# A change to a kernel

A Trainium2 kernel in raw Bass. Each change is traced through the code before it is run; then its result is given, and at the end why.

## The inputs

From the reference program:

~~~python
D_MODEL = 1024
BATCH = 1
SEQ = 512
DEPTH = 1
DEC_BATCH = 1
DEC_SEQ = 64
PAST_LEN = 512
CHUNK = 64
SB_HEAD_DIM = 64
SB_HEADS = D_MODEL // 128
SB_WIDTH = SB_HEADS * SB_HEAD_DIM
SB_QBLOCK = 128
LRU_WIDTH = D_MODEL // 2
LRU_BLOCKS = 8
LRU_BLOCK_DIM = LRU_WIDTH // LRU_BLOCKS
LRU_C = 8.0
CONV_W = 4
SSM_INNER = D_MODEL // 2
SSM_HEAD_DIM = 64
SSM_HEADS = SSM_INNER // SSM_HEAD_DIM
SSM_GROUPS = 2
SSM_HPG = SSM_HEADS // SSM_GROUPS
SSM_STATE = 128
SSM_CONV_DIM = SSM_INNER + 2 * SSM_GROUPS * SSM_STATE
MIX_WIDTH = SB_WIDTH + LRU_WIDTH + SSM_INNER
N_BRANCH = 3
IN_SPLITS = (SB_WIDTH, 2 * SB_WIDTH, 3 * SB_WIDTH,
             3 * SB_WIDTH + LRU_WIDTH, 3 * SB_WIDTH + 2 * LRU_WIDTH,
             3 * SB_WIDTH + 2 * LRU_WIDTH + SSM_INNER,
             3 * SB_WIDTH + 2 * LRU_WIDTH + SSM_INNER + SSM_CONV_DIM)
IN_PROJ_WIDTH = IN_SPLITS[-1] + SSM_HEADS
N_EXPERT_GROUPS = 4
EXPERTS_PER_GROUP = 8
N_EXPERTS = N_EXPERT_GROUPS * EXPERTS_PER_GROUP
~~~

The reference program's inputs, by name, type and shape:

~~~text
x_prompt: float32 [1, 512, 1024]
x_sample: float32 [1, 64, 1024]
cache_sb_k: float32 [1, 1, 512, 8, 64]
cache_sb_v: float32 [1, 1, 512, 8, 64]
state_lru_conv: float32 [1, 1, 3, 512]
state_lru_h: float32 [1, 1, 512]
state_ssm_conv: float32 [1, 1, 3, 1024]
state_ssm_h: float32 [1, 1, 8, 64, 128]
g_mix: float32 [1, 1024]
w_in: float32 [1, 1024, 4104]
w_gate: float32 [1, 1024, 3072]
b_gate: float32 [1, 3072]
w_branch_out: float32 [1, 1536, 1024]
w_out: float32 [1, 1024, 1024]
lru_conv_w: float32 [1, 4, 512]
lru_conv_b: float32 [1, 512]
lru_w_a: float32 [1, 8, 64, 64]
lru_b_a: float32 [1, 512]
lru_w_x: float32 [1, 8, 64, 64]
lru_b_x: float32 [1, 512]
lru_lambda: float32 [1, 512]
ssm_conv_w: float32 [1, 4, 1024]
ssm_conv_b: float32 [1, 1024]
ssm_dt_bias: float32 [1, 8]
ssm_a_log: float32 [1, 8]
ssm_d: float32 [1, 8]
ssm_norm_g: float32 [1, 512]
g_ffn: float32 [1, 1024]
w_router_group: float32 [1, 1024, 4]
b_router_group: float32 [1, 4]
w_router_expert: float32 [1, 1024, 32]
b_router_expert: float32 [1, 32]
w_expert_gate: float32 [1, 32, 1024, 512]
w_expert_up: float32 [1, 32, 1024, 512]
w_expert_down: float32 [1, 32, 512, 1024]
g_final: float32 [1024]
~~~

## The kernel

This version passes the check below. Parts that the changes do not touch are left out, as marked.

~~~python
from contextlib import ExitStack
import concourse.bass as bass
from concourse import mybir
F32 = mybir.dt.float32
F32R = mybir.dt.float32r
I32 = mybir.dt.int32
U32 = mybir.dt.uint32
ALU = mybir.AluOpType
ACT = mybir.ActivationFunctionType
AXX = mybir.AxisListType.X
P = 128
D = 1024
# ... lines 13 to 16 left out
HALF = T // 2
KD = D // P
# ... lines 19 to 21 left out
HD = 64
PAIRS = HEADS // 2
KB = SEQ // P
# ... lines 25 to 33 left out
SAMP = SEQ + GAP
# ... lines 35 to 43 left out
DE = D // 2
# ... lines 45 to 68 left out
for _b in range(3):
    for _c in range(KD):
        UNITS += [("gate", _b * D + _c * P)]
# ... lines 72 to 77 left out
UIX = {u: i for i, u in enumerate(UNITS)}
# ... lines 79 to 97 left out
for _b in range(3):
    for _c in range(KD):
        for _h in range(2):
            ITEMS += [("g", _c, _h, UIX[("gate", _b * D + _c * P)], 0, _b),
# ... lines 102 to 107 left out
for _i, _it in enumerate(ITEMS):
    IDX[(_it[0],) + _it[1:3] + _it[5:]] = _i
FIRST_OF, LAST_OF = {}, {}
for _i, _it in enumerate(ITEMS):
# ... lines 112 to 115 left out
SLOT, BEFORE, ARRIVAL = {}, {}, {}
# ... lines 117 to 135 left out
SPLIT_AT = {u: max(0, FIRST_OF[u] - AHEAD) for u, v in enumerate(UNITS) if v[0] != "branch" or v[1] > 0}
# ... lines 137 to 140 left out
SPLIT_NO = {u: n for n, u in enumerate(SPLITS)}
# ... lines 142 to 198 left out
for _i, _s in enumerate((26, 28)):
    job(MIX1 + _s, "mix_split", 1, _i)
for _t, _s in enumerate((34, 40, 48, 56, 63)):
# ... lines 202 to 219 left out
def trunk_and_experts(nc, a, o):
    ctx = ExitStack()
    with ctx:
        def sb(name, shape, dt=F32):
            return ctx.enter_context(nc.sbuf_tensor(name, shape, dt))
        def ps(name, shape):
            return ctx.enter_context(nc.psum_tensor(name, shape, F32))
# ... lines 227 to 278 left out
        def pair_r(s, part, k):
            v = ring_r if s < NSLOT else early_r
            s %= NSLOT
            return v[:, 2 * s + part:2 * s + part + 3:2, k, :]
# ... lines 283 to 351 left out
        w_u = at(wexp_off + 8192, 2 * KD, DE)
        w_d = at(wexp_off + 16384, 2 * (DE // P), D)
# ... lines 354 to 382 left out
        rank, first, expert, blk_no, place, col, side, is_over, div = (at(take(2 * NT), 2, NT) for _ in range(9))
# ... lines 384 to 388 left out
        xg = at(take(D), D)
        xT = at(take(D), KD, P)
        hidT = at(take(DE), DE // P, P)
        gate_t = at(take(DE), DE)
        hid = at(take(DE), DE)
        y_off = take(D)
        w_g = [at(wexp_off, 2 * KD, DE), at(take(2 * KD * DE), 2 * KD, DE)]
        assert cut[0] <= front
        y_high = region("y_high", y_off, D)
        y_rest = region("y_rest", g_ffn_off, D)
        over_high = region("over_high", u2_off, D)
        over_rest = region("over_rest", u2_off + D, D)
        over_hot = region("over_hot", u2T_off + D, NT * P)
        square = [at(wexp_off + 16384 + 512 * i, 512) for i in range(2 * NT)]
        col_weight = at(merged_off + D + 2 * NT * P + 2 * NT * NPC, 2 * NT, NPC)
        cs = [small]
        def tiny(*dims):
            n = 1
            for d in dims:
                n *= d
            cs[0] += n
            assert cs[0] <= small + SMALL
            return at(cs[0] - n, *dims)
        w_dt_h = tiny(KD * 8)
        ssq = tiny(8)
        rstd = tiny(8)
        sp_x, sp_e, sp_u, sp_l, sp_m, sp_p = (tiny(44) for _ in range(6))
        dt_sb = sp_x[:, 0:40].rearrange("p (t h) -> p t h", t=NT)
        a_exp = tiny(8)
        dA = tiny(NT, 8)
        ls4 = tiny(WT)
        ls4n = tiny(WT)
        acs = tiny(8)
        ea = tiny(8)
        cd = tiny(8)
        ssy = tiny(2)
        rsy = tiny(2)
        ss2 = tiny(8)
        rs2 = tiny(8)
        w_r = tiny(KD, 36)
        w_dt_hr = region("w_dt_high_r", small, KD * 8).rearrange("p (k n) -> p k n", k=KD)
        w_dt_rr = region("w_dt_rest_r", w_dt_off, KD * 8).rearrange("p (k n) -> p k n", k=KD)
        w_sel = tiny(2, NT)
        ss3 = tiny(2, NT)
        rs3 = tiny(8)
        rev = tiny(NE)
        iota_f = tiny(NE)
        tok_id = tiny(NT).bitcast(I32)
        iota_i = tiny(NE).bitcast(I32)
        tok_f = tiny(NT)
        tab = tiny(NPC).bitcast(I32)
        slot_tok = tiny(NPC)
        slot_weight = tiny(NPC)
        weight_now = tiny(1)
        idx_now = tiny(1).bitcast(I32)
        over_total = tiny(1).bitcast(I32)
        over_expert = tiny(OVB).bitcast(I32)
        assert cs[0] <= small + SMALL
        pj = ps("pj", [P, 2, 512])
        za = ps("za", [P, 2, 512])
        zb = ps("zb", [P, 2, 512])
        zz = [za, zb]
        oa = ps("oa", [P, 512])
        ms = ps("ms", [P, 512])
        def add_bank(k):
            return (pj, zb)[k % NBANK // 2][:, k % 2, :]
        u2d = nc.dram_tensor("u2d", (T, D), F32, kind="Internal").ap()
        names = """
            route_ps route_in routed mix_high mix_rest vp_in consts gmix_in ut_u ut_h high_r rest_r wdt_r
            gb_zero par_in bc_in kp_in par_up ssq_r var_r std_r xn_r pe_par xt_ps ut_r pj_full pj_act pj_dve
            kp_ps kp_r ko_ps ko_r dt_ps dt_raw dt_r z_r nab_r ln_e l_r sp_r zw_r s_sum w_r_ o_r o_out q_zero
            masked conv_c silu_t silu_r turn_ps turn_r lruw_in lruw_z lru_ps lru_tr lru_ac lru_gt lru_m2
            lru_mu lru_h ob_r hs_ps hs_r td_r dec_ps acs_r d_r ea_r em_r e_r m_r xdt_r xdd_r tz_r mix_ps
            hcd_r h_r y0_r y1_r y2_r yg_r ssy_r vy_r sy_r yn_r yt_ps oc_r so_ps so_r so_out v_out tl_out
            tl_ps tl_r gm_r gains_in u2_r u2t_ps u2t_r lg_ps lg_r ids_r fexp_in fexp_r idx_r idx_seen xg_in
            xt2_ps xt2_a xt2_d wu_in wd_in gate_done up_done gate_th gate_mul hid_r hidt_ps hidt_r down_a
            down_b yh_r yl_r hot_r sc_ps sc_r over_ps over_r fin_r fin_out dve_c pool_c sp_dve sp_act lru_pool side_dma""".split()
        S = {n: sem(n) for n in names}
        x_in = [sem(f"x_in{t}") for t in range(NT)]
        wg_in = [sem(f"wg_in{s}") for s in range(2)]
# ... lines 469 to 474 stand in the diff
            return S["pj_act"] if e == 0 else S["pj_dve"], v
        def wait_drained(eng, n):
            s, v = drained(n)
            eng.wait_ge(s, v)
        def rows(ap, lo, n):
            return ap.rearrange("l (r p) -> (l r) p", p=P)[lo:lo + n, :]
        def att_view(buf, u):
            kind, hp, kb = ATT[u]
            if kind == "p":
                return buf[:, :, 0:SEQ - kb * P]
            return buf[0:P if kb < KB else DEC, 0, :]
        def mix_part(br, i):
            if br == 1:
                return slice(2 * i, 2 * i + 2), slice(0, T)
            return slice(0, WT), slice(TT[i][0], TT[i][0] + TT[i][1])
        def tw_cols(t):
            o0, n = TT[t]
            lo = o0 if t < NT - 1 else SAMP
            return lo, n
        block = ctx.enter_context(nc.Block())
        @block.sync
        def _(sp):
            def reload_x(t):
                o0, n = TT[t]
                src = a["x_prompt"][0, o0:o0 + n, :] if t < NT - 1 else a["x_sample"][0]
                sp.dma_start(h[0:n, t, :], src).then_inc(x_in[t], 16)
            for t, (o0, n) in enumerate(TT):
                src = a["x_prompt"][0, o0:o0 + n, :] if t < NT - 1 else a["x_sample"][0]
                sp.dma_start(x0[0:n, t, :], src).then_inc(x_in[t], 16)
            for u, unit in enumerate(UNITS):
                if u == 4:
                    sp.dma_start(kp_raw, a["cache_sb_k"][0, 0].rearrange("(b p) h d -> p b (h d)", p=P)
                                 ).then_inc(S["kp_in"], 16)
                if u == 8:
                    sp.dma_start(vp_sb, a["cache_sb_v"][0, 0].rearrange("(b p) h d -> p b (h d)", p=P)
                                 ).then_inc(S["vp_in"], 16)
                if BEFORE[u] is not None:
                    sp.wait_ge(S["pj_full"], LAST_OF[BEFORE[u]] + 1)
                if u == OUT_EARLY:
                    sp.wait_ge(S["mix_rest"], 2 + NT)
                    sp.wait_ge(S["pj_full"], MIX1 + 8 * KD)
                    sp.wait_ge(S["so_out"], 32)
                    sp.wait_ge(S["tl_out"], 16 * 6)
                if u == OUTU + 2:
                    sp.wait_ge(S["pj_full"], IDX[("g", KD - 1, 1, 2)] + 1)
                    reload_x(0)
                if unit[0] == "branch":
                    src = a["w_branch_out"][0, unit[1] * W:(unit[1] + 1) * W, 256 * unit[2]:256 * unit[2] + 256]
                    dst = (raw4 if unit[1] else ring4)[SLOT[u]]
                else:
                    w = a[{"in": "w_in", "gate": "w_gate", "out": "w_out"}[unit[0]]]
                    src = w[0, :, unit[1]:unit[1] + P]
                    dst = raw[SLOT[u]]
                sp.dma_start(dst, src.rearrange("(k p) n -> p k n", p=P)).then_inc(unit_in[SLOT[u]], 16)
            for t in range(1, NT):
# ... lines 530 to 544 stand in the diff
            sp.wait_ge(S["so_out"], 32)
            sp.wait_ge(S["tl_out"], 16 * 6)
            load("gate", None, 0, EPAIRS)
            sp.wait_ge(S["pj_full"], NITEM)
            for s in range(2):
                sp.wait_ge(u2_out[s], 16 * ((NT + 1 - s) // 2))
            load("up", None, 0, EPAIRS)
            load("down", None, 0, EPAIRS)
            sp.wait_ge(S["xg_in"], 16)
            load("gate", None, 1, 1 + EPAIRS, 1)
            with sp.Fori(0, EPAIRS // 2 - 1) as ii:
                for turn in range(2):
                    i = 2 * ii + turn
                    load("gate", i + 2, i + 2, i + 2 + EPAIRS, turn)
                    load("up", i + 1, i + 1, i + 1 + EPAIRS)
                    load("down", i + 1, i + 1, i + 1 + EPAIRS)
            last = EPAIRS - 1
            load("up", last, last, last + EPAIRS)
            load("down", last, last, last + EPAIRS)
            sp.wait_ge(S["routed"], 2)
            total = sp.value_load(over_total[0:1, 0:1], min_val=0, max_val=OVB)
            with ExitStack() as more:
                for j in range(OPAIRS):
                    more.enter_context(sp.If(total > j))
                    ids = [sp.value_load(over_expert[0:1, c:c + 1], min_val=0, max_val=NE - 1)
                           for c in (j, j + OPAIRS)]
                    load("gate", EPAIRS + j, *ids, turn=(EPAIRS + j) % 2)
                    load("up", EPAIRS + j, *ids)
                    load("down", EPAIRS + j, *ids)
            for t, (o0, n) in enumerate(TT):
                sp.wait_ge(S["fin_r"], t + 1)
                dst = o["y_p"][0, o0:o0 + n, :] if t < NT - 1 else o["y_s"][0]
                sp.dma_start(dst, h[0:n, t, :]).then_inc(S["fin_out"], 16)
            sp.wait_ge(S["fin_out"], 16 * NT)
            for name, n in (("v_out", 2), ("tl_out", 6), ("so_out", 2)):
                sp.wait_ge(S[name], 16 * n)
            for s in range(2):
                sp.wait_ge(ko_out[s], 16 * ((NT + 1 - s) // 2))
                sp.wait_ge(u2_out[s], 16 * ((NT + 1 - s) // 2))
        @block.tensor
        def _(pe):
            def gain_turn():
                pe.wait_ge(S["gmix_in"], 16)
                pe.transpose(ms[:, 0:KD], st_a[0:KD, :], ident[0:KD, 0:KD]).then_inc(S["pe_par"], 1)
            def params(_):
                pe.wait_ge(S["consts"], 7)
                pe.wait_ge(S["par_in"], 16 * (len(PAR_ROWS) + 2))
                pe.wait_ge(S["par_up"], 1)
                pe.transpose(ms[:, 0:NPAR], st_a[0:NPAR, :], ident[0:NPAR, 0:NPAR])
                pe.transpose(oa[:, 0:NST], st_b[0:NST, :], ident[0:NST, 0:NST]).then_inc(S["pe_par"], 1)
            def x_turn(t):
                n = TT[t][1]
                z = zz[t % 2]
                if t == 0:
                    pe.wait_ge(S["consts"], 1)
                pe.wait_ge(S["xn_r"], t + 1)
                if t >= 2:
                    pe.wait_ge(S["ut_u"], t - 1)
                for k in range(KD):
                    m = pe.transpose(z[:, k // 4, (k % 4) * P:(k % 4) * P + n], x0[0:n, t, k * P:(k + 1) * P],
                                     ident[0:n, 0:n])
                m.then_inc(S["xt_ps"], 1)
            def product(out, left, right, k, last=KD):
                pe.matmul(out, left[0], right[0], start=k == 0, stop=False)
                pe.matmul(out, left[0], right[1], start=False, stop=False)
                return pe.matmul(out, left[1], right[0], start=False, stop=k == last - 1)
            def item(n):
                it = ITEMS[n]
                kind, c, hh, u, ct = it[:5]
                if n >= 2:
                    wait_drained(pe, n - 2)
                if kind == "q" and c == 0:
                    pe.wait_ge(S["ut_r"], NT if hh else -(-HALF // P))
                s = SLOT.get(u)
                if u in SPLIT_NO:
                    pe.wait_ge(S["rest_r"], SPLIT_NO[u + 1 if kind in "vzo" else u] + 1)
                elif u is not None:
                    pe.wait_ge(unit_in[s], 16 * ARRIVAL[u])
                cols = slice(hh * HALF, (hh + 1) * HALF)
                bank = pj[:, n % 2, :]
# ... lines 625 to 661 left out
            def past_keys(i):
                if i == 0:
                    pe.wait_ge(S["kp_in"], 16)
# ... lines 665 to 680 left out
            def dt_turn(_):
                wait_drained(pe, IDX[("dt", 0, 1)])
                pe.wait_ge(S["ko_r"], NT)
                for t, (o0, n) in enumerate(TT):
# ... lines 685 to 708 left out
            def att_after(u):
# ... lines 710 to 712 left out
                first = kb == (KB - 1 if kind == "p" else KB)
                if not first or kind == "d":
# ... lines 715 to 717 left out
                if kind == "p":
                    n = SEQ - kb * P
                    for e in range(2):
                        if not first:
# ... lines 722 to 725 left out
                else:
                    n = P if kb < KB else DEC
                    if not first:
# ... lines 729 to 733 left out
            def att_values(u):
                kind, hp, kb = ATT[u]
                w = att_a[u % 2]
                if u == 0:
                    wait_drained(pe, IDX[("v", 1, NT - 1)])
                    pe.wait_ge(S["vp_in"], 16)
# ... lines 740 to 769 left out
            def ssm_turn(t):
                lo, n = tw_cols(t)
# ... lines 772 to 777 left out
                for j in range(6):
                    z = ms if j < WT else oa
                    m = pe.transpose(z[0:n, (j % WT) * P:(j % WT + 1) * P], xconv[:, j, lo:lo + n], ident)
# ... lines 781 to 792 left out
            def ssd_decay(c):
# ... lines 794 to 807 left out
                lo, _ = tw_cols(c)
                for g in range(GROUPS):
                    m = pe.matmul(zb[0:n, 0, g * n:(g + 1) * n], xconv[:, 4 + g, lo:lo + n],
                                  xconv[:, 6 + g, lo:lo + n], start=True, stop=True)
                m.then_inc(S["dec_ps"], 1)
            def ssd_mix(c):
                o0, n = TT[c]
                lo, _ = tw_cols(c)
# ... lines 816 to 828 left out
                if c > 0:
                    state = hT if c < NT - 1 else hS
                    for g in range(GROUPS):
                        pe.matmul(oa[0:n, g * 256:(g + 1) * 256], xconv[:, 6 + g, lo:lo + n],
# ... lines 833 to 847 left out
                pe.wait_ge(S["turn_r"], 2 * NT)
                pe.transpose(oa[0:TAILS, 0:P], tails, ident).then_inc(S["tl_ps"], 1)
            def state_out(i):
                pe.wait_ge(S["h_r"], NT - 1 + i)
                state = [hT, hS][i]
                for j in range(WT):
                    m = pe.transpose(ms[:, j * P:(j + 1) * P], state[:, j * P:(j + 1) * P], ident)
                m.then_inc(S["so_ps"], 1)
            def ffn_turn(t):
                o0, n = TT[t]
                z = zz[t % 2]
                pe.wait_ge(S["u2_r"], t + 1)
                if t >= 2:
                    pe.wait_ge(S["u2t_r"], t - 1)
                for k in range(KD):
                    m = pe.transpose(z[:, k // 4, (k % 4) * P:(k % 4) * P + n], u2[t % 2][0:n, k * P:(k + 1) * P],
                                     ident[0:n, 0:n])
                m.then_inc(S["u2t_ps"], 1)
                if t == 0:
                    pe.wait_ge(S["side_dma"], 32)
                    pe.wait_ge(S["so_r"], 2)
                pe.wait_ge(S["u2t_r"], t + 1)
                for k in range(KD):
                    m = pe.matmul(ms[0:n, t * 36:(t + 1) * 36], u2T[t % 2][:, k, 0:n], w_r[:, k, :],
                                  start=k == 0, stop=k == KD - 1)
                m.then_inc(S["lg_ps"], 1)
            def scatter(i, parts, behind=True):
                for k in parts:
                    q, t = divmod(k, NT)
                    o0, n = TT[t]
                    if k == 0:
                        pe.wait_ge(S["hot_r"], i + 1)
                        if behind:
                            pe.wait_ge(S["sc_r"], 2 * NT * i)
                    if k == 3:
                        pe.wait_ge(S["yl_r"], 2 * i + 2)
                    pe.wait_ge(S["yl_r"], 2 * i + q + 1)
                    if k >= NBANK:
                        pe.wait_ge(S["sc_r"], 2 * NT * i + k - NBANK + 1)
                    bank = add_bank(k)
                    half = slice(q * 512, (q + 1) * 512)
                    pe.matmul(bank[0:n, :], slot_hot[:, o0:o0 + n], y_high[:, half], start=True, stop=False)
                    pe.matmul(bank[0:n, :], slot_hot[:, o0:o0 + n], y_rest[:, half], start=False, stop=True
                              ).then_inc(S["sc_ps"], 1)
            def scatter_over(j):
                for k in range(2 * NT):
                    t, q = divmod(k, 2)
                    o0, n = TT[t]
                    if k == 0:
                        pe.wait_ge(S["hot_r"], EPAIRS + j + 1)
                    pe.wait_ge(S["yl_r"], 2 * (EPAIRS + j) + q + 1)
                    if k < 2:
                        pe.wait_ge(S["sc_r"], 2 * NT * (EPAIRS - 1))
                    else:
                        pe.wait_ge(S["over_r"], 2 * NT * j + k - 1)
                    half = slice(q * 512, (q + 1) * 512)
                    pe.matmul(pj[0:n, q, :], over_hot[:, o0:o0 + n], over_high[:, half], start=True, stop=False)
                    pe.matmul(pj[0:n, q, :], over_hot[:, o0:o0 + n], over_rest[:, half], start=False, stop=True
                              ).then_inc(S["over_ps"], 1)
                pe.wait_ge(S["over_r"], 2 * NT * (j + 1))
            def expert_pair(i, turn, before=True, over=None, first=False):
                mix = before and over is None
                pe.wait_ge(S["xg_in"], (i + 1) * 16)
                if before:
                    pe.wait_ge(S["hidt_r"], i)
                else:
                    pe.wait_ge(S["routed"], 3)
                for k in range(KD):
                    z = oa if k < KD // 2 else ms
                    m = pe.transpose(z[:, (k % 4) * P:(k % 4 + 1) * P],
                                     xg.rearrange("s (p k) -> s k p", k=KD)[:, k, :], ident)
                m.then_inc(S["xt2_ps"], 1)
                if mix:
                    scatter(i - 1, range(6), not first)
                pe.wait_ge(S["xt2_a"], i + 1)
                pe.wait_ge(S["xt2_d"], i + 1)
                par, n_turn = turn
                for b, (w, done) in enumerate(((w_g[par], "gate_done"), (w_u, "up_done"))):
                    if b == 0:
                        pe.wait_ge(wg_in[par], (n_turn + 1) * 32)
# ... lines 928 to 933 stand in the diff
                    m.then_inc(S[done], 1)
                if mix:
                    scatter(i - 1, (6, 7))
                pe.wait_ge(S["hid_r"], i + 1)
                for k in range(DE // P):
                    m = pe.transpose(oa[:, k * P:(k + 1) * P],
                                     hid.rearrange("s (p k) -> s k p", k=DE // P)[:, k, :], ident)
                m.then_inc(S["hidt_ps"], 1)
                if mix:
                    scatter(i - 1, (8, 9))
                    pe.wait_ge(S["sc_r"], 2 * NT * (i - 1) + 8)
                pe.wait_ge(S["hidt_r"], i + 1)
                pe.wait_ge(S["wd_in"], (i + 1) * 32)
                for q, done in enumerate(("down_a", "down_b")):
                    if before:
                        pe.wait_ge(S["yl_r"], 2 * i + q - 1)
                    for k in range(DE // P):
                        for j in range(2):
                            m = pe.matmul(zb[j * BLK:(j + 1) * BLK, q, :], hidT[:, k, j * BLK:(j + 1) * BLK],
                                          w_d[:, j * (DE // P) + k, q * 512:(q + 1) * 512],
                                          start=k == 0, stop=k == DE // P - 1)
                    m.then_inc(S[done], 1)
            def ranks():
                pe.wait_ge(S["route_in"], 1)
                pe.matmul(ms[:, 0:NT * NE], u_strict, hot_sum, start=True, stop=False)
                pe.matmul(ms[:, 0:NT * NE], ones, tile_base[:, 0:NT, :], start=False, stop=True)
                pe.matmul(ms[:, NT * NE:(NT + 1) * NE], ones, tile_base[:, NT, :], start=True, stop=True
                          ).then_inc(S["route_ps"], 1)
            def table():
                pe.wait_ge(S["route_in"], 2)
                for c in range(2 * NT):
                    m = pe.matmul(ms[:, 0:NPC], place_hot[:, c, :], col_hot[:, c, :], start=c == 0,
                                  stop=c == 2 * NT - 1)
                m.then_inc(S["route_ps"], 1)
                pe.wait_ge(S["route_in"], 3)
                for c in range(2 * NT):
                    m = pe.matmul(ms[:, P:P + NPC], place_hot[:, c, :], col_weight[:, c, :], start=c == 0,
                                  stop=c == 2 * NT - 1)
                m.then_inc(S["route_ps"], 1)
            steps = {f.__name__: f for f in (past_keys, keys_out, dt_turn, att_scores, att_after, att_values,
                                             state_in, ssm_turn, lru, ssd_decay, ssd_mix, ssd_turn, tails_turn,
                                             state_out, ffn_turn, params)}
            for t in range(NT):
                x_turn(t)
                if t == 0:
                    gain_turn()
            for n in range(NITEM + 1):
                for name, args in JOBS.get(n, []):
                    if name in steps:
                        steps[name](*args)
                if n < NITEM:
                    item(n)
            ranks()
            table()
            expert_pair(0, (0, 0), before=False)
            expert_pair(1, (1, 0), first=True)
            with pe.Fori(1, EPAIRS // 2) as ii:
                expert_pair(2 * ii, (0, ii))
                expert_pair(2 * ii + 1, (1, ii))
            pe.wait_ge(S["routed"], 2)
            total = pe.value_load(over_total[0:1, 0:1], min_val=0, max_val=OVB)
            with ExitStack() as more:
                for j in range(OPAIRS):
                    more.enter_context(pe.If(total > j))
                    expert_pair(EPAIRS + j, ((EPAIRS + j) % 2, (EPAIRS + j) // 2), over=j)
                    scatter_over(j)
            scatter(EPAIRS - 1, range(2 * NT))
        @block.scalar
        def _(act):
            act.dma_start(st_a[0:KD, :], a["g_mix"][0].rearrange("(r p) -> r p", p=P)).then_inc(S["gmix_in"], 16)
            def x_norm(t):
                n = TT[t][1]
                act.wait_ge(x_in[t], 16)
                act.activation(junk[0:n, :], x0[0:n, t, :], ACT.Square, accum_out=ssq[0:n, t:t + 1]
                               ).then_inc(S["ssq_r"], 1)
                act.wait_ge(S["var_r"], t + 1)
                act.activation(rstd[0:n, t:t + 1], ssq[0:n, t:t + 1], ACT.Sqrt).then_inc(S["std_r"], 1)
            def gain_up():
                act.wait_ge(S["pe_par"], 1)
                act.activation(gains_mix, ms[:, 0:KD], ACT.Copy).then_inc(S["par_up"], 1)
# ... lines 1014 to 1039 left out
            def item(n):
# ... lines 1041 to 1046 left out
                lo = hh * HALF
                if kind == "q":
                    if n == 0:
                        act.wait_ge(S["q_zero"], 1)
                    act.activation(q2[0:HD, 0, c, lo:lo + HALF], bank[0:HD, 0:HALF], ACT.Copy, scale=HD ** -0.5)
                    m = act.activation(q2[HD:P, 1, c, lo:lo + HALF], bank[HD:P, 0:HALF], ACT.Copy,
                                       scale=HD ** -0.5)
                elif kind in "vz":
# ... lines 1055 to 1059 left out
                    dst = v_sb if kind == "v" else z2
                    m = act.activation(dst[0:r, t, 256 * c:256 * (c + 1)], bank[0:r, 0:256], ACT.Copy,
                                       scale=1.0 if kind == "v" else 0.5)
                elif kind == "dt":
                    if hh == 0:
                        act.wait_ge(S["xt_ps"], NT)
                    m = act.activation(dtT[0:8, lo:lo + HALF], bank[0:8, 0:HALF], ACT.Copy)
                elif kind in ("x", "r"):
                    j = c + (XT if kind == "r" else 0)
                    dst = xp[j % 2]
# ... lines 1070 to 1073 left out
                    if hh == 0:
                        m = act.activation(dst[:, GAP:GAP + HALF], bank[:, 0:HALF], ACT.Copy)
                    else:
                        act.activation(dst[:, GAP + HALF:GAP + SEQ], bank[:, 0:SEQ - HALF], ACT.Copy)
                        m = act.activation(dst[:, SAMP + GAP:SAMP + GAP + DEC], bank[:, SEQ - HALF:HALF], ACT.Copy)
# ... lines 1079 to 1101 left out
            def keys_out(t):
# ... lines 1103 to 1110 left out
                dst = o["k_p"][0, 0, o0:o0 + n] if t < NT - 1 else o["k_s"][0, 0]
                act.dma_start(dst.rearrange("s h d -> s (h d)"), ko[t % 2][0:n, :]).then_inc(ko_out[t % 2], 16)
# ... lines 1113 to 1202 left out
            def tails_turn(_):
# ... lines 1204 to 1207 left out
                for q, tag in enumerate("ps"):
# ... lines 1209 to 1245 left out
            def expert_pair(i, turn, before=True, over=None):
# ... lines 1247 to 1249 left out
                act.wait_ge(S["gate_done"], i + 1)
# ... lines 1251 to 1253 left out
                for q, done in enumerate(("down_a", "down_b")):
# ... lines 1255 to 1257 left out
                    half = slice(q * 512, (q + 1) * 512)
                    if over is None:
                        if before and q == 0:
                            act.wait_ge(S["sc_ps"], 2 * NT * i)
                        act.activation(y_high[:, half], zb[:, q, :], ACT.Copy, scale=weight_now
                                       ).then_inc(S["yh_r"], 1)
                    else:
# ... lines 1265 to 1269 left out
                        act.activation(over_high[:, half], zb[:, q, :], ACT.Copy, scale=weight_now
# ... lines 1271 to 1317 left out
        def bc(v, *shape):
            return v.to_broadcast(list(shape))
        @block.vector
        def _(dve):
# ... lines 1322 to 1335 left out
            def x_turn(t):
# ... lines 1337 to 1341 left out
                for b in range(2):
                    m = dve.tensor_tensor(u_rest[:, 4 * b:4 * b + 4, o0:o0 + n],
                                          z[:, b, :].rearrange("p (k l) -> p k l", k=4)[:, :, 0:n],
                                          bc(gains_mix[:, 4 * b:4 * b + 4].unsqueeze(2), P, 4, n), ALU.mult)
# ... lines 1346 to 1378 left out
            def item(n):
# ... lines 1380 to 1385 left out
                lo = hh * HALF
                if kind == "k":
                    m = dve.tensor_copy(kT[:, c, lo:lo + HALF], bank[:, 0:HALF])
                elif kind == "b":
# ... lines 1390 to 1392 left out
                    dst = merged[c // 2][:, c % 2, lo:lo + HALF] if br == 0 else gtmp[k % 2]
# ... lines 1394 to 1399 left out
                    m = dve.scalar_tensor_tensor(out=dst, in0=gsb[k % 2], scalar=1.0, in1=bank[:, 0:HALF],
                                                 op0=ALU.add, op1=ALU.mult)
                elif kind == "o":
                    t, q = c, hh
                    r = TT[t][1]
                    if q == 0:
                        dve.wait_ge(x_in[t], 32)
# ... lines 1407 to 1413 left out
            def dt_turn(_):
# ... lines 1415 to 1417 left out
                link(dve.tensor_tensor(dt_sb[:, 0:4, :], ms[:, 0:32].rearrange("p (t e) -> p t e", t=4),
                                       bc(rowc[:, 0:8].unsqueeze(1), P, 4, 8), ALU.add))
# ... lines 1420 to 1439 left out
                dve.scalar_tensor_tensor(out=dA, in0=dt_sb, scalar=-1.0, in1=bc(a_exp.unsqueeze(1), P, NT, 8),
                                         op0=ALU.mult, op1=ALU.mult).then_inc(S["dt_r"], 1)
            def att_scores(u):
# ... lines 1443 to 1445 left out
                if kind == "p":
                    dve.tensor_tensor(z[:, :, 0:P], z[:, :, 0:P], bc(att_mask.unsqueeze(1), P, 2, P), ALU.add
                                      ).then_inc(S["masked"], 1)
                    dve.wait_ge(S["masked"], u + 2)
                elif kb == KB:
                    v = z[0:DEC, 0, :].rearrange("p (c q) -> p c q", c=HEADS)
                    dve.tensor_tensor(v, v, bc(att_mask[0:DEC, 0:DEC].unsqueeze(1), DEC, HEADS, DEC), ALU.add
# ... lines 1453 to 1465 left out
            def conv(j):
# ... lines 1467 to 1475 left out
                for q, lo in enumerate((SEQ, SAMP + DEC)):
                    v = tails[:, q * 36 + base:q * 36 + base + GAP * nt].rearrange("p (k c) -> p k c", k=GAP)
                    dve.tensor_copy(v[:, :, c], src[:, lo:lo + GAP])
                dst = (xconv if ssm else xc)[:, c, :]
# ... lines 1480 to 1483 left out
                link(dve.tensor_scalar(dst, src[:, 0:TW], cpar[:, w0:w0 + 1], cpar[:, b0:b0 + 1],
                                       ALU.mult, ALU.add))
                for k in range(1, CW):
                    w = w0 + k * nt
                    m = dve.scalar_tensor_tensor(out=dst, in0=src[:, k:k + TW], scalar=cpar[:, w:w + 1], in1=dst,
# ... lines 1489 to 1510 left out
            def lru_scan(c):
# ... lines 1512 to 1518 left out
                for q, last in enumerate((SEQ - 1, SAMP + DEC - 1)):
# ... lines 1520 to 1529 left out
            def ssd_decay(c):
# ... lines 1531 to 1539 left out
                dve.tensor_tensor(e, src, bc(acs[0:n, :].unsqueeze(2), n, HEADS, n), ALU.subtract
                                  ).then_inc(S["d_r"], 1)
            def ssd_exp(c):
# ... lines 1543 to 1548 left out
                for g in range(GROUPS):
                    k = dve.tensor_tensor(mm[:, 4 * g:4 * g + 4, :], e[:, 4 * g:4 * g + 4, :],
                                          bc(zb[0:n, 0, g * n:(g + 1) * n].unsqueeze(1), n, 4, n), ALU.mult)
                k.then_inc(S["m_r"], 1)
            def ssd_mix(c):
# ... lines 1554 to 1559 left out
                if c > 0:
                    dve.wait_ge(S["yt_ps"], c)
                    link(dve.tensor_tensor(t3, oa[0:n, :].rearrange("p (e d) -> p e d", e=HEADS),
                                           bc(ea[0:n, :].unsqueeze(2), n, HEADS, HD), ALU.mult))
# ... lines 1564 to 1584 left out
            def ssd_turn(c):
# ... lines 1586 to 1588 left out
                dve.tensor_tensor(out_mix[2][:, :, o0:o0 + n], oa[:, :].rearrange("p (j l) -> p j l", j=WT)[:, :, 0:n],
                                  bc(cpar[:, g:g + 4].unsqueeze(2), P, WT, n), ALU.mult).then_inc(S["oc_r"], 1)
# ... lines 1591 to 1608 left out
            def per(v, k):
                return bc(v.unsqueeze(2), P, NT, k)
            def across(v, k=NT):
                return bc(v.unsqueeze(1), P, k, v.shape[-1])
            def one_hot(ts, dst, values, top, cand, key, keys):
                nt, k = ts.stop - ts.start, values.shape[-1]
                dst, values, cand = (v[:, ts] for v in (dst, values, cand))
                top, key = top[:, ts], key[:, ts]
                def wide(v):
                    return bc(v.unsqueeze(2), P, nt, k)
# ... lines 1619 to 1622 left out
                link(dve.tensor_tensor(dst, across(keys, nt), wide(key), ALU.is_equal))
            def choose(ts):
# ... lines 1625 to 1634 left out
                for t in range(ts.start, ts.stop):
                    m = dve.tensor_tensor(e_masked[:, t, :].rearrange("p (g e) -> p g e", g=NG),
                                          e_lg[:, t, :].rearrange("p (g e) -> p g e", g=NG),
                                          bc(g_cand[:, t, :].unsqueeze(2), P, NG, EPG), ALU.add)
# ... lines 1639 to 1658 left out
            def floor_div(dst, src, d):
                link(dve.tensor_scalar(dst, src, 1.0 / d, 0.5 / d - 0.5, ALU.mult, ALU.add))
                link(dve.tensor_scalar(dst, dst, ROUND, None, ALU.add))
                link(dve.tensor_scalar(dst, dst, ROUND, None, ALU.subtract))
            def routing():
# ... lines 1664 to 1670 left out
                def pick(dst, v):
                    link(dve.tensor_tensor(picked, both_hot, bc(v, P, 2, NT, NE), ALU.mult))
                    link(dve.tensor_reduce(dst, picked, AXX, ALU.add))
                def each(v):
                    return v.unsqueeze(1).unsqueeze(1)
# ... lines 1676 to 1680 left out
                pick(rank, ms[:, 0:NT * NE].rearrange("p (t e) -> p t e", t=NT).unsqueeze(1))
# ... lines 1682 to 1686 left out
                pick(first, each(over_start))
# ... lines 1688 to 1691 left out
                link(dve.scalar_tensor_tensor(out=first, in0=first, scalar=-1.0, in1=div, op0=ALU.add, op1=ALU.add))
                link(dve.tensor_scalar(div, first, float(OPAIRS), None, ALU.is_ge))
                link(dve.scalar_tensor_tensor(out=first, in0=div, scalar=-float(OPAIRS), in1=first,
                                              op0=ALU.mult, op1=ALU.add))
                link(dve.tensor_scalar(first, first, float(EPAIRS), None, ALU.add))
                for own, over in ((side, div), (col, first)):
# ... lines 1698 to 1704 left out
                dve.tensor_tensor(place_hot, bc(iota_pf.unsqueeze(1), P, k2, P), bc(flat[0].unsqueeze(2), P, k2, P),
                                  ALU.is_equal)
                link(dve.tensor_tensor(col_hot, bc(iota_f[:, 0:NPC].unsqueeze(1), P, k2, NPC),
                                       bc(flat[1].unsqueeze(2), P, k2, NPC), ALU.is_equal))
# ... lines 1709 to 1715 left out
                link(dve.tensor_tensor(over_cmp, bc(over_incl.unsqueeze(1), P, OVB, NE),
                                       bc(iota_f[:, 0:OVB].unsqueeze(2), P, OVB, NE), ALU.is_le))
# ... lines 1718 to 1727 left out
                dve.tensor_tensor(col_weight, bc(iota_f[:, 0:NPC].unsqueeze(1), P, k2, NPC),
                                  bc(flat[1].unsqueeze(2), P, k2, NPC), ALU.is_equal)
# ... lines 1730 to 1756 left out
            def expert_pair(i, turn, before=True, over=None, first=False):
                mix = before and over is None
                behind = not first
# ... lines 1760 to 1768 left out
                dve.wait_ge(S["up_done"], i + 1)
# ... lines 1770 to 1773 left out
                if over is None:
                    dve.tensor_scalar(slot_hot, tok_no, slot_tok[:, bass.ds(i, 1)], None, ALU.is_equal)
                    dve.tensor_copy(weight_now, slot_weight[:, bass.ds(i, 1)]).then_inc(S["hot_r"], 1)
                    for q in range(2):
                        half = slice(q * 512, (q + 1) * 512)
                        dve.wait_ge(S["yh_r"], 2 * i + q + 1)
                        dve.scalar_tensor_tensor(out=y_rest[:, half], in0=zb[:, q, :],
                                                 scalar=weight_now, in1=y_high[:, half],
                                                 op0=ALU.mult, op1=ALU.subtract).then_inc(S["yl_r"], 1)
                else:
                    dve.tensor_scalar(over_hot, tok_no, slot_tok[:, i:i + 1], None, ALU.is_equal)
                    dve.tensor_copy(weight_now, slot_weight[:, i:i + 1]).then_inc(S["hot_r"], 1)
                    for q in range(2):
                        half = slice(q * 512, (q + 1) * 512)
                        dve.wait_ge(S["yh_r"], 2 * i + q + 1)
                        dve.scalar_tensor_tensor(out=over_rest[:, half], in0=zb[:, q, :],
                                                 scalar=weight_now, in1=over_high[:, half],
# ... lines 1791 to 1824 left out
            expert_pair(1, (1, 0), first=True)
# ... lines 1826 to 1843 left out
        def _(pool):
# ... lines 1845 to 1847 left out
            def mask(dst, src, op, fill, step, ch):
                pool.affine_select(out=dst, in_=src, pattern=[[step, P]], compare_op=op, fill=fill, base=0,
# ... lines 1850 to 1852 left out
            lo = 0
            for name, k in PAR_ROWS:
                if name == "g_mix":
                    lo += k
                    continue
                src = a[name][0]
                if len(src.shape) == 1:
                    src = src.rearrange("(r p) -> r p", p=P)
                elif len(src.shape) == 2:
                    src = src.rearrange("k (r p) -> (k r) p", p=P)
                pool.dma_start(st_a[lo:lo + k, :], src).then_inc(S["par_in"], 16)
                lo += k
# ... lines 1865 to 1868 left out
            for lo, n, name in ((0, 8, "ssm_dt_bias"), (8, 8, "ssm_a_log"), (16, 8, "ssm_d"),
                                (24, 4, "b_router_group"), (28, 32, "b_router_expert")):
                pool.dma_start(rowc[:, lo:lo + n], a[name][0:1, :].partition_broadcast(P)
# ... lines 1872 to 1888 left out
            for lo, k, name in ((0, NG, "w_router_group"), (NG, NE, "w_router_expert")):
                pool.dma_start(w_r[:, :, lo:lo + k], a[name][0].rearrange("(k p) n -> p k n", p=P)
# ... lines 1891 to 1915 left out
            def lru_weights():
# ... lines 1917 to 1921 left out
                for g, name in enumerate(("lru_w_a", "lru_w_x")):
                    blocks = a[name][0].rearrange("(c q) i j -> q i c j", q=2)
                    for q in range(2):
                        half = slice(q * HD, (q + 1) * HD)
                        pool.dma_start(lru_w[half, g, :, half], blocks[q]).then_inc(S["lruw_in"], 16)
# ... lines 1927 to 1942 left out
            def decays(c):
# ... lines 1944 to 1948 left out
                pool.tensor_tensor(td, bc(u_incl[0:n, 0:n].unsqueeze(1), n, HEADS, n),
                                   bc(dA[0:n, c, :].unsqueeze(2), n, HEADS, n), ALU.mult).then_inc(S["td_r"], 1)
            def ssd_decay(c):
# ... lines 1952 to 1956 left out
                pool.tensor_tensor(e, e, bc(ssd_mask[0:n, 0:n].unsqueeze(1), n, HEADS, n), ALU.add
# ... lines 1958 to 1963 left out
                pool.tensor_tensor(xdt[0:n], xs3, bc(dt_sb[0:n, c, :].unsqueeze(2), n, HEADS, HD), ALU.mult
# ... lines 1965 to 1972 left out
            def ssd_mix(c):
# ... lines 1974 to 1976 left out
                if c > 0:
                    pool.wait_ge(S["ea_r"], c + 1)
                    s3 = state.rearrange("p (e d) -> p e d", e=HEADS)
                    pool.tensor_tensor(s3, s3, bc(cd.unsqueeze(2), P, HEADS, HD), ALU.mult).then_inc(S["hcd_r"], 1)
                xs3 = xs_tok[0:n, c, :].rearrange("p (e d) -> p e d", e=HEADS)
                pool.tensor_tensor(xs3, xs3, bc(rowc[0:n, 16:24].unsqueeze(2), n, HEADS, HD), ALU.mult
# ... lines 1983 to 2022 left out
            def expert_pair(i, turn, before=True):
# ... lines 2024 to 2049 left out
def kernel(**inputs):
# ... lines 2051 to 2055 left out
    for name, x in inputs.items():
        arrays["in_" + name] = np.ascontiguousarray(x)
        a[name] = nc.dram_tensor("in_" + name, arrays["in_" + name].shape, F32, kind="ExternalInput").ap()
    for name, shape in OUTS:
        o[name] = nc.dram_tensor("out_" + name, shape, F32, kind="ExternalOutput").ap()
# ... lines 2061 to 2063 left out
~~~

## The check

Each version is built for the chip and then run in the instruction-level simulator with its race detector on. The run must end, and the outputs must be finite and agree with the reference within bounds. A version can fail by a data race, a semaphore race, a deadlock, NaN or inf, wrong values, a read of memory that it has not written, or a refusal by the build. The simulator fills memory that was never written with NaN and refuses most reads of bytes that still belong to an earlier tile. The race detector takes semaphore waits and drains, with what follows from them, as order. Queue order serves between TensorE's matmuls and transposes, except in the row-tile case below; on another engine it does not order a compute instruction's write after an earlier compute instruction's read, whatever the distance. It also counts as data races, when nothing orders them, two engines on one PSUM bank and 32-partition quadrant, reads included; two matmuls from different row tiles of one tiling mode into one bank and quadrant; and two Pool instructions in which different Q7 cores both read or both write the same 16 partitions, the cores being counted from each operand's start partition. A wait on an engine's compute instruction covers its earlier compute instructions. Most reads of SBUF or PSUM bytes last written under another tensor's name are refused, padding included.

## Change 1, to the kernel above

~~~diff
--- before.py
+++ after.py
@@ -469,6 +469,8 @@
         ko_out = [sem(f"ko_out{s}") for s in range(2)]
         u2_out = [sem(f"u2_out{s}") for s in range(2)]
         unit_in = [sem(f"unit_in{s}") for s in range(NSLOT)]
+        wg_more, wu_more = x_in[0:2], x_in[2]
+        MORE = 32
         unit_in += [sem("out_in")] * NSLOT
         def drained(n):
             e, v = DRAINED[n]
@@ -530,15 +532,20 @@
                 reload_x(t)
             def load(kind, i, first, second, turn=0):
                 name, dst, used, before, arrived = {
-                    "gate": ("w_expert_gate", w_g[turn], "gate_done", 2, wg_in[turn]),
-                    "up": ("w_expert_up", w_u, "up_done", 1, S["wu_in"]),
-                    "down": ("w_expert_down", w_d, "down_b", 1, S["wd_in"])}[kind]
+                    "gate": ("w_expert_gate", w_g[turn], "gate_done", 2, (wg_in[turn], wg_more[turn])),
+                    "up": ("w_expert_up", w_u, "up_done", 1, (S["wu_in"], wu_more)),
+                    "down": ("w_expert_down", w_d, "down_b", 1, (S["wd_in"],))}[kind]
                 if i is not None:
                     sp.wait_ge(S[used], i - before + 1)
                 k = (DE if kind == "down" else D) // P
-                for j, w in enumerate((first, second)):
-                    half = dst[:, k * j:k * (j + 1), :].rearrange("p k f -> p (k f)").unsqueeze(1)
-                    sp.dma_start(half, expert_w(name, w)).then_inc(arrived, 16)
+                kp = k // len(arrived)
+                for part, landed in enumerate(arrived):
+                    for j, w in enumerate((first, second)):
+                        lo = k * j + kp * part
+                        piece = dst[:, lo:lo + kp, :]
+                        n = piece.shape[1] * piece.shape[2]
+                        sp.dma_start(piece.rearrange("p k f -> p (k f)").unsqueeze(1),
+                                     expert_w(name, w)[:, :, n * part:n * (part + 1)]).then_inc(landed, 16)
             def expert_w(name, e):
                 return a[name][0].rearrange("e (p k) f -> p e (k f)", p=P)[:, bass.ds(e, 1), :]
             sp.wait_ge(S["gm_r"], 4 * KD)
@@ -928,6 +935,11 @@
                     else:
                         pe.wait_ge(S["wu_in"], (i + 1) * 32)
                     for k in range(KD):
+                        if k == KD // 2:
+                            if b == 0:
+                                pe.wait_ge(wg_more[par], (n_turn + 1) * 32 + MORE)
+                            else:
+                                pe.wait_ge(wu_more, (i + 1) * 32 + MORE)
                         for j in range(2):
                             m = pe.matmul(za[j * BLK:(j + 1) * BLK, b, :], xT[:, k, j * BLK:(j + 1) * BLK],
                                           w[:, j * KD + k, :], start=k == 0, stop=k == KD - 1)
~~~

### Trace

1. The diff, in order.
 - Hunk 1 adds `wg_more, wu_more = x_in[0:2], x_in[2]` and `MORE = 32`. No new semaphore is made; `x_in[0]`, `x_in[1]` and `x_in[2]` get a second use.
 - Hunk 2 alters `load`. Each gate or up half is cut into two parts along k, and part 1 increments `wg_more[turn]` or `wu_more`. Down stays one part. Destinations are `w_g[0]`, `w_g[1]`, `w_u`, `w_d` in SBUF.
 - Hunk 3 alters PE's `expert_pair`: at `k == KD // 2` it waits on the second semaphore. The matmuls still write `za[.., b, :]`.

2. Shapes. KD = 8 and DE = 512. For gate, k = 8 and `len(arrived)` = 2, so kp = 4.
 - The order is part 0: lo = 0 (first expert) and 8 (second); part 1: lo = 4 and 12. Each piece is [128, 4, 512], n = 2048.
 - The source is `"e (p k) f -> p e (k f)"`, 4096 long, cut at 0:2048 and 2048:4096. That gives k 0..3 and k 4..7, the same k as in the destination.
 - For down, k = 4, kp = 4, lo = 0 and 4, n = 4096 and the slice is 0:4096, as before.
 - Both sides have shape [128, 1, n] and one dtype, from the sync queue. Partitions are dim 0. The operands are legal and the bytes complete.

3. PE's use of the parts. Does any matmul read a piece before its wait? It reads `w[:, j * KD + k, :]`.
 - For k = 0..3 it reads rows 0..3 and 8..11, part 0. The old semaphore now counts two part-0 DMAs, 32 a load, so `(n_turn + 1) * 32` still means both landed.
 - For k = 4..7 it reads rows 4..7 and 12..15, part 1, behind the new wait. This closes by `if k == KD // 2`, provided the new counts are right.

4. Base of the counts. Every `x_in[t]` gets 16 from the first load of `x0`.
 - `reload_x(0)` at `u == OUTU + 2` adds 16, and `for t in range(1, NT)` with `reload_x(t)` gives the others 16. Base 32 = MORE.
 - Gate pair 0 (par 0, n_turn 0) waits for 64 on `x_in[0]`: 16 + 16 + 32, the full sum.
 - Pair 1 waits for 64 on `x_in[1]`. Pair 2 (par 0, n_turn 1) waits for 96.
 - Up pair i waits `(i + 1) * 32 + 32` on `x_in[2]`. In the loop `n_turn` is `ii`, and the last trip follows the same form as `wg_in`. Overflow pairs use `(EPAIRS + j) // 2`, the same count as their loads.
 - No wait asks for more than arrives, so no deadlock comes from the numbers.

5. Later reuse. Can load i+2's increments meet pair i's wait? The gate load waits `gate_done` at i - 2 + 1, which PE signals after both of its gate waits for pair i - 2. The up load waits `up_done` at i, after pair i - 1's waits. Both close.

6. The old waits on these semaphores. ACT has `act.wait_ge(x_in[t], 16)` in `x_norm`. Those feed every later projection and precede the reloads, which wait for the last gate item on `pj_full`. Closed.
 DVE's item "o" has `if q == 0: dve.wait_ge(x_in[t], 32)`. That wait is meant to say the reload of x tile t has landed in `h`. Can the new increments meet it instead?

7. `x_in[2]`. The first up load follows `sp.wait_ge(S["pj_full"], NITEM)` and the `u2_out` waits. `u2_out[0]` at 16 * 3 covers u2 tiles 0, 2 and 4, made from the residual sums of the o items. DVE's wait for tile 2 is thus behind it, and with it the reload. Closed.

8. `x_in[1]`. Its first new increment is `load("gate", None, 1, 1 + EPAIRS, 1)`, after `pj_full`, the `u2_out` waits and `xg_in`. `u2_out[1]` at 32 covers tiles 1 and 3. Closed.

9. `x_in[0]`. Its first new increment is `load("gate", None, 0, EPAIRS)`, called with `i` None, so without the `gate_done` wait. Directly before it stand only waits on `gm_r` at 4 * KD, `so_out` and `tl_out`. The `pj_full` wait at NITEM comes on the next line, after the load.
 - `gm_r` counts the merged branches by its name and its 4 * KD; the o items multiply that merged result by w_out, so they follow it. `so_out` and `tl_out` are state and tail outputs. None waits for DVE's o item of tile 0.
 - SP issued `reload_x(0)` and never waits on `x_in[0]` itself.
 - The lines giving `BEFORE` for the last out units are left out; the printed waits contain none on a drained o item.

10. The count by hand. `x_in[0]` is 16 after the start. `reload_x(0)` can contribute up to 16, one per SDMA engine as each finishes; the gate's two part-1 DMAs can contribute 32 more.
 - If the reload has brought 10 and the gate DMAs 6, `x_in[0]` reads 32 and DVE proceeds while part of `h[:, 0, :]` has not landed.
 - Does the common sync queue prevent this? The Trainium skill's DMA page says completion is not FIFO per issuing engine and that two DMAs in flight sharing one semaphore can pass a wait early. So no.
 - Before the change only the reload could carry the count from 16 to 32. Now different, unordered increments can meet that wait. The consequence in data would be a read of `h` tile 0 racing its DMA, but the wait itself is ambiguous first.

11. Remaining places. The `za` banks and start/stop flags are unchanged. The PE waits added between matmuls need no new drain. The final sum on each semaphore is consumed by PE's waits.

12. Ranking. Shapes, coverage and totals hold. The one fault is `x_in[0]`: the early gate load's part 1 increments it while DVE's `wait_ge(x_in[0], 32)` for the reload is still open. It rests on the program's ordering rather than on a lucky timing. A semaphore race is forecast, with a possible data race on `h` only behind it. The residual doubt is an unseen ordering through the left-out `BEFORE` table.

Verdict before the run: it fails with a semaphore race (chance of passing: 10 in 100).

### Result

The version failed with a semaphore race.

~~~text
SemaphoreRace: DVE (I-9570) waits for semaphore $237 x_in0 >= 32, which can be met by SP (I-239) (incremented it to 32) and also by SP (I-253) (incremented it to 64): on hardware the wait may pass after either.
~~~

## Trying a fix

Steps 9 and 10 found this fault: DVE's I-9570 waits for `x_in0` at 32, SP's I-239 is the reload, and I-253, reaching 64, a part-1 gate load. The repair must order that load after the reload's increments; SP waiting on `x_in[0]` does so.

~~~diff
--- before.py
+++ after.py
@@ -552,4 +552,5 @@
             sp.wait_ge(S["so_out"], 32)
             sp.wait_ge(S["tl_out"], 16 * 6)
+            sp.wait_ge(x_in[0], 32)
             load("gate", None, 0, EPAIRS)
             sp.wait_ge(S["pj_full"], NITEM)
~~~

SP issues the gate load only after both loads of x tile 0 have brought `x_in[0]` to 32. Its increments then follow every increment that DVE's wait counts, which suffices even if DVE waits later. The reload was issued earlier and needs nothing after the new wait, so no deadlock should arise. Counts and storage stay the same. `x_in[1]` and `x_in[2]` are first reused behind `pj_full` at NITEM; the remaining risk is a fault hidden behind this one. Chance of passing: 88 in 100.

The patched version passed the check.

The run passed, so the SP wait removes the race; the patched version was not run on a chip. It cures the fault: no gate increment can fill the reload's count. It gives up the first gate load's overlap with an unfinished reload. The try's "must" is too strict: an order after DVE's wait is also safe. Moving the `pj_full` wait at NITEM ahead of that load would likely give that order, but would put the load after every item. Reading I-239 and I-253 as particular DMAs rests on their counts.

## Why change 1 failed

An increment that a wait for at least a count did not count is safe when ordered after that wait, or after the increments it counted; the message shows a load ordered after neither. In the starting kernel only the reload could raise `x_in[0]` from 16 to 32.

A run on a chip can be harmed: as the Trainium skill's DMA page allows an early pass, DVE's o item could find tile 0 of `h` stale. The lines in which that item would read `h` are left out, and this was not run.

The trace in hindsight. Steps 9 and 10 decided it. Recounted: base 16 + 16 = 32, first PE wait 64, example 16 + 10 + 6 = 32.

Step 9 looked at both orders that would do: it found no wait behind DVE's o item, and no wait by SP on `x_in[0]`. The patched version supplies the second. It read the meaning of `gm_r` from its name, and step 12 kept a doubt about the left-out `BEFORE` table; the message settles the ordering, though not what `gm_r` counts. Steps 7 and 8 rest on left-out code that makes `u2` from the o items; the patched version's pass agrees with their conclusion, but does not prove that reasoning.

To carry over. When a change reuses a semaphore, list every wait for at least a count on it, old and new, and show that each increment the wait does not count is ordered after that wait, or after the increments it counts; a correct final sum does not show this, nor does a shared DMA queue.
